# A change to a kernel

A Trainium2 kernel in raw Bass. Each change is traced through the code before it is run; then its result is given, and at the end why.

## The inputs

From the reference program:

~~~python
D_MODEL = 1024
BATCH = 1
SEQ = 512
DEPTH = 1
DEC_BATCH = 8
DEC_SEQ = 1
PAST_LEN = 256
PAGE_SIZE = 128
SSD_EXPAND = 2
D_INNER = SSD_EXPAND * D_MODEL
SSD_HEAD_DIM = 64
SSD_HEADS = D_INNER // SSD_HEAD_DIM
SSD_GROUPS = 4
SSD_HPG = SSD_HEADS // SSD_GROUPS
SSD_STATE = 128
SSD_CONV = 4
SSD_CONV_DIM = D_INNER + 2 * SSD_GROUPS * SSD_STATE
SSD_CHUNK = 128
NSA_HEADS = 16
NSA_KV_HEADS = 4
NSA_GQ = NSA_HEADS // NSA_KV_HEADS
NSA_HEAD_DIM = 64
CMP_LEN = 32
CMP_STRIDE = 16
CMP_RATIO = CMP_LEN // CMP_STRIDE
CMP_HIDDEN = 2 * NSA_HEAD_DIM
SEL_BLOCK = 64
SEL_TOPN = 16
SEL_FORCE = 1.0e4
WINDOW = 512
QUERY_BLOCK = 128
MEM_TOKENS = 256
MEM_HEADS = 4
MEM_HEAD_DIM = 256
D_FF = 2816
FFN_CONV = 3
ROPE_THETA = 10000.0
EPS = 1e-6
N_BRANCH = 3
IN_SIZES = (D_INNER, SSD_CONV_DIM, SSD_HEADS, NSA_HEADS * NSA_HEAD_DIM,
            6 * NSA_KV_HEADS * NSA_HEAD_DIM, 3 * NSA_HEADS, MEM_HEADS * MEM_HEAD_DIM,
            N_BRANCH * D_MODEL)
D_IN_PROJ = sum(IN_SIZES)
~~~

The reference program's inputs, by name, type and shape:

~~~text
x_prompt: float32 [1, 512, 1024]
x_sample: float32 [8, 1, 1024]
cache_nsa_cmp_k: float32 [1, 20, 128, 4, 64]
cache_nsa_cmp_v: float32 [1, 20, 128, 4, 64]
cache_nsa_sel_k: float32 [1, 20, 128, 4, 64]
cache_nsa_sel_v: float32 [1, 20, 128, 4, 64]
state_nsa_win_k: float32 [1, 8, 256, 4, 64]
state_nsa_win_v: float32 [1, 8, 256, 4, 64]
state_ssd_conv: float32 [1, 8, 3, 3072]
state_ssd: float32 [1, 8, 32, 64, 128]
cache_mem_k: float32 [1, 8, 256, 4, 256]
cache_mem_v: float32 [1, 8, 256, 4, 256]
state_ffn_conv: float32 [1, 8, 2, 5632]
page_table: int32 [8, 2]
mem_prompt: float32 [1, 256, 1024]
norm_mix: float32 [1, 1024]
w_in: float32 [1, 1024, 11856]
b_merge: float32 [1, 3, 1024]
ssd_conv_w: float32 [1, 4, 3072]
ssd_conv_b: float32 [1, 3072]
ssd_dt_bias: float32 [1, 32]
ssd_a_log: float32 [1, 32]
ssd_d: float32 [1, 32]
ssd_norm: float32 [1, 2048]
w_ssd_o: float32 [1, 2048, 1024]
nsa_q_norm: float32 [1, 64]
nsa_k_norm: float32 [1, 3, 64]
cmp_k_pe: float32 [1, 32, 64]
cmp_k_w1: float32 [1, 2048, 128]
cmp_k_w2: float32 [1, 128, 64]
cmp_v_pe: float32 [1, 32, 64]
cmp_v_w1: float32 [1, 2048, 128]
cmp_v_w2: float32 [1, 128, 64]
w_nsa_o: float32 [1, 1024, 1024]
mem_norm: float32 [1, 1024]
w_mem_kv: float32 [1, 1024, 2048]
mem_q_norm: float32 [1, 256]
mem_k_norm: float32 [1, 256]
w_mem_o: float32 [1, 1024, 1024]
w_out: float32 [1, 1024, 1024]
norm_ffn: float32 [1, 1024]
w_up: float32 [1, 1024, 5632]
ffn_conv_w: float32 [1, 3, 5632]
ffn_conv_b: float32 [1, 5632]
w_down: float32 [1, 2816, 1024]
~~~

## The kernel

This version passes the check below. Parts that the changes do not touch are left out, as marked.

~~~python
from contextlib import ExitStack
import numpy as np
import concourse.bass as bass
from concourse import mybir
F32 = mybir.dt.float32
F32R = mybir.dt.float32r
I32 = mybir.dt.int32
ACT = mybir.ActivationFunctionType
ALU = mybir.AluOpType
AX_X = mybir.AxisListType.X
P = 128
D_MODEL = 1024
SEQ = 512
DEC = 8
COLS = SEQ + DEC
PAST = 256
PAGE = 128
PAGES = PAST // PAGE
KC = D_MODEL // P
TT = SEQ // P
D_INNER = 2048
DI = D_INNER // P
SSD_HEADS = 32
# ... lines 24 to 29 left out
HEADS = 16
KV = 4
GQ = HEADS // KV
HD = 64
CMP_LEN = 32
CMP_STRIDE = 16
NCP = SEQ // CMP_STRIDE - 1
NCS = PAST // CMP_STRIDE - 1
# ... lines 38 to 45 left out
ROWS = DEC * HEADS
DIAG = P + HEADS
PROMPT = slice(0, SEQ)
SAMPLE = slice(SEQ, COLS)
class Order:
    def __init__(self, eng, sem):
        self.eng, self.sem, self.base, self.n = eng, sem, 0, 0
# ... lines 53 to 55 left out
    def settle(self):
        self.eng.wait_ge(self.sem, self.base + self.n)
    def enter(self, i, per, first=0):
# ... lines 59 to 63 left out
class Stage:
    taken = []
    def __init__(self, nc, ctx):
        self.nc, self.ctx = nc, ctx
    def sb(self, name, shape, dt=F32):
        return self.ctx.enter_context(self.nc.sbuf_tensor(name, shape, dt))
    def ps(self, name, shape):
        return self.ctx.enter_context(self.nc.psum_tensor(name, shape, F32))
    def sem(self, name):
        sem = self.nc.alloc_semaphore(name)
        Stage.taken.append(sem)
        return sem
    @staticmethod
    def retire_semaphores(nc):
        nc.clear_and_free_semaphores(Stage.taken)
        Stage.taken.clear()
        nc.all_engine_barrier()
# ... lines 81 to 89 left out
    def __init__(self, s, name, w_dram, raw=None, rings_of=None):
        self.w, self.kin, self.tiles = w_dram, w_dram.shape[2], w_dram.shape[0]
# ... lines 92 to 98 left out
        self.landed = [s.sem(f"{name}_landed{u}") for u in range(2)]
        self.high, self.low, self.used = s.sem(name + "_high"), s.sem(name + "_low"), s.sem(name + "_used")
        self.begun = False
    def begin(self, block, rings_from=None):
        @block.sync
        def _(sp):
            if rings_from is not None:
                sp.wait_ge(rings_from.low, rings_from.total)
            for b in range(2):
                self.load_piece(sp, 0, b)
        @block.gpsimd
        def _(pool):
            for b in range(2):
                self.write_low_of(pool, 0, b)
# ... lines 113 to 118 left out
    def load_piece(self, sp, i, b):
        t, j = b // self.per, b % self.per
        n = self.chunks(j)
        src = self.w[bass.ds(i * 2 + t, 1), :, j * KC:j * KC + n].rearrange("a p k m -> (a p) k m")
        sp.dma_start(self.raw[:, b % 2, 0:n], src).then_inc(self.landed[b % 2], 16)
    def chunks(self, j):
        return min(KC, self.kin - j * KC)
    def load(self, sp):
        for b in range(2 if self.begun else 0, 2 * self.per):
            if b >= 2:
                sp.wait_ge(self.low, b - 1)
            self.load_piece(sp, 0, b)
        with sp.Fori(1, self.tiles // 2) as i:
            for b in range(2 * self.per):
                sp.wait_ge(self.low, i * (2 * self.per) + (b - 1))
                self.load_piece(sp, i, b)
# ... lines 135 to 159 left out
    def multiply(self, pe, i, b, out, x, chunk, parts, start=True, stop=True):
# ... lines 161 to 189 left out
        block = ctx.enter_context(nc.Block())
        names = [n for n in c if n in d]
        @block.sync
        def _(sp):
            for n in range(2):
                half = slice(n * KC // 2, (n + 1) * KC // 2)
                sp.dma_start(x[:, half, :], d["x"][:, half, :]).then_inc(loaded, 16)
            for n in names:
                sp.dma_start(c[n][:], d[n]).then_inc(loaded, 16)
            sp.wait_ge(loaded, 16 * (2 + len(names)))
# ... lines 200 to 206 left out
        squared, summed, scaled = s.sem(name + "_squared"), s.sem(name + "_summed"), s.sem(name + "_scaled")
        act_order, normed, high, low = (s.sem(name + x) for x in ("_act", "_normed_k", "_high", "_low"))
        landed = s.sem(name + "_landed")
        block = ctx.enter_context(nc.Block())
# ... lines 211 to 213 left out
            def _(sp):
                for n in range(4):
                    sp.dma_start(src[:, n * QUARTER:(n + 1) * QUARTER, :],
                                 src_dram[:, n * QUARTER:(n + 1) * QUARTER, :]).then_inc(landed, 16)
# ... lines 218 to 238 left out
        def _(pe):
            for k in range(chunks):
                pe.wait_ge(squared, k + 1)
                for n, part in enumerate(parts):
                    w = part.stop - part.start
                    mm = pe.matmul(total[:, n, 0:w], ones[:, :], sq[:, k % 2, part], start=k == 0,
                                   stop=k == chunks - 1)
                mm.then_inc(summed, 1)
# ... lines 247 to 276 left out
        dve_order, stored, silu_done = s.sem("ssd_dve"), s.sem("ssd_stored"), s.sem("ssd_silu_done")
        block = ctx.enter_context(nc.Block())
        @block.sync
        def _(sp):
            steps.load(sp)
            sp.dma_start(conv_s[:], d["ssd_state_conv"]).then_inc(state_landed, 16)
            w.load(sp)
            sp.wait_ge(silu_done, XBC)
            sp.dma_start(d["out_p_conv"], tails[:]).then_inc(stored, 16)
            sp.dma_start(d["out_s_conv"], conv_s[:]).then_inc(stored, 16)
            sp.wait_ge(stored, 32)
        @block.gpsimd
        def _(pool):
            w.write_low(pool)
# ... lines 291 to 379 left out
        self.both = s.sb("dt_both", [H, 2, DEC])
# ... lines 381 to 388 left out
        self.dve_order, self.act_order, self.pe_order, self.ready, self.exped, self.expand_landed = (
            s.sem("dt_" + n) for n in ("dve", "act", "pe", "ready", "exped", "expand_landed"))
        self.expand = scratch
    def load(self, sp):
        sp.dma_start(self.expand, self.d["expand"]).then_inc(self.expand_landed, 16)
    def dve_all(self, dve):
        H = SSD_HEADS
        c, dt_raw, dxs, both, dtar, dts, dta = self.c, self.dt_raw, self.dxs, self.both, self.dtar, self.dts, self.dta
# ... lines 397 to 399 left out
        act_order, pe_order, ready, exped = self.act_order, self.pe_order, self.ready, self.exped
# ... lines 401 to 455 left out
        for n, src in enumerate((self.dts, self.dta)):
# ... lines 457 to 462 left out
        rows = self.dtar[:, :, 0, :]
# ... lines 464 to 475 left out
def scan(nc, d, c, xbct, zt, dxs, dtr, ec, wend, cdec, negcum, cumt, scratch):
    W = HPG * HEAD_P
    XC = W // P
    HC = DI // 2
# ... lines 480 to 515 left out
        turned, gained, gated, dve_order, made_r = (s.sem("sc_" + x) for x in (
            "turned", "gained", "gated", "dve", "made_r"))
        diag_ready, on_rows, outer, stepped, read_out = (s.sem("sc_" + x) for x in (
            "diag_ready", "on_rows", "outer", "stepped", "read_out"))
        landed, stored = [s.sem(f"sc_landed{u}") for u in range(TT)], [s.sem(f"sc_stored{u}") for u in range(TT)]
        sample_x, prompt_stored = s.sem("sc_sample_x"), s.sem("sc_prompt_stored")
        block = ctx.enter_context(nc.Block())
# ... lines 523 to 531 left out
            def copy(g, k):
                pos = slice(k * P, (k + 1) * P)
                pool.tensor_copy(bc[:, k % 2, 0, :], at(xbct, g + DI)[:, pos])
                pool.tensor_copy(bc[:, k % 2, 1, :], at(xbct, g + (DI + GROUPS))[:, pos])
                pool.tensor_copy(xs[:, k % 2], xbct[:, bass.ds(g * XC, XC), pos]).then_inc(copied, 1)
# ... lines 537 to 544 left out
                    ins = pool.tensor_tensor(diag[:, k % 2, n], c["ident"][:].unsqueeze(1).broadcast_to([P, G2, P]),
                                             xbct[:, first:first + G2, col].broadcast_to([P, G2, P]), ALU.mult)
# ... lines 547 to 769 left out
def gain_and_square(nc, c, zt, split, r, following):
    with ExitStack() as ctx:
# ... lines 772 to 774 left out
        squared, summed, act_order, gained, high, low = (s.sem("gn_" + x) for x in (
            "squared", "summed", "act", "gained", "high", "low"))
        block = ctx.enter_context(nc.Block())
# ... lines 778 to 796 left out
        def _(pe):
            for k in range(DI):
                pe.wait_ge(squared, k + 1)
                for m, part in enumerate(HALF_PARTS):
                    mm = pe.matmul(total[:, m, 0:HALF], c["ones"][:], sq[:, k % 2, part], start=k == 0,
                                   stop=k == DI - 1)
                mm.then_inc(summed, 1)
        @block.vector
        def _(dve):
            def split_chunk(k):
                dve.wait_ge(high, k + 1)
                dve.tensor_tensor(split[:, 1, k, :], zt[:, k, :], split[:, 0, k, :].bitcast(F32),
                                  ALU.subtract).then_inc(low, 1)
# ... lines 810 to 818 left out
def merge_branch(nc, d, c, name, n, w, src, kin, h, mixed, r, following=None):
    with ExitStack() as ctx:
# ... lines 821 to 824 left out
        pg = s.ps(name + "_pg", [P, 2, 2, 512])
        po = s.ps(name + "_po", [P, 2, 2, 512])
        gated, evacuated, dve_order, high, low = (s.sem(name + x) for x in (
            "_gated", "_evacuated", "_dve", "_src_high", "_src_low"))
        block = ctx.enter_context(nc.Block())
        @block.sync
        def _(sp):
            w.load(sp)
        @block.gpsimd
        def _(pool):
            w.write_low(pool)
        @block.tensor
        def _(pe):
            with pe.Fori(0, KC // 2) as i:
                for u in range(2):
# ... lines 840 to 842 left out
                    if whole:
                        pe.wait_ge(low, kin)
# ... lines 845 to 848 left out
        def _(act):
            act.preload_act_table(ACT.Sigmoid)
            bias = c["b_merge"][:, n * KC:(n + 1) * KC]
# ... lines 852 to 854 left out
            def turn(i, last):
                for u in range(2):
# ... lines 857 to 860 left out
                    act.activation(halves(gate[:, u, :]), pg[:, u, :, 0:HALF], ACT.Sigmoid,
                                   bias=bias[:, bass.ds(t, 1)]).then_inc(gated, 1)
# ... lines 863 to 884 left out
        if following is not None:
            following.begin(block)
NQ = HEADS // 2
NR = NQ + KV
CK, CV, SV = NR, NR + 2, NR + 4
# ... lines 890 to 896 stand in the diff
        sq = s.sb("nq_sq", [P, COLS])
        r = s.sb("nq_r", [P, COLS])
        n = s.sb("nq_n", [P, 2, COLS])
        t2 = s.sb("nq_t2", [P, COLS])
# ... lines 901 to 903 left out
        evacuated, stored, squared, summed, logged, scaled, normed, turned = (s.sem("nq_" + x) for x in (
# ... lines 905 to 907 left out
        block = ctx.enter_context(nc.Block())
        def turns(eng, turn):
            turn(0, (1,), (), False)
            with eng.Fori(1, NR // 2) as i:
                turn(i, (0, 1), (0, 1), False)
            turn(NR // 2, (0,), (0, 1), False)
            with eng.Fori(NR // 2 + 1, w.tiles // 2 - 1) as i:
                turn(i, (), (), False)
# ... lines 916 to 922 stand in the diff
            sp.dma_start(d["out_cmp"], qk[:, CK:CK + 4, :]).then_inc(stored, 16)
            sp.dma_start(d["out_v"], vt[:]).then_inc(stored, 16)
            sp.wait_ge(stored, 48)
        @block.gpsimd
        def _(pool):
            w.write_low(pool)
        @block.tensor
        def _(pe):
            def turn(i, norm, rotate, last):
                for u in range(2):
# ... lines 933 to 935 left out
                    if u in norm:
# ... lines 937 to 939 left out
                        mm.then_inc(summed, 1)
                    if u in rotate:
# ... lines 942 to 944 left out
                        mm.then_inc(turned, 1)
            turns(pe, turn)
        @block.scalar
        def _(act):
            act.preload_act_table_set("natural_log_exp_and_others")
            w.write_first(act)
            for name, table in tables.items():
                act.dma_start(table[:], d[name]).then_inc(tables_landed, 16)
            def turn(i, norm, rotate, last):
                for u in range(2):
                    t = i * 2 + u
                    if u in norm:
                        act.wait_ge(evacuated, t + 2)
                        act.activation(sq[:], at(qk, t - 1), ACT.Square).then_inc(squared, 1)
                    w.write_ahead(act, i, u, last)
                    if u in norm:
                        act.wait_ge(summed, t)
                        if rotate:
                            act.wait_ge(normed, t - 1)
                        act.activation(halves(r[:]), pss[:, :, 0:HALF], ACT.Ln, scale=1.0 / HD,
                                       bias=c["eps"][:, 0:1]).then_inc(logged, 1)
                        act.wait_ge(logged, t)
                        act.activation(r[:], r[:], ACT.Exp, scale=-0.5).then_inc(scaled, 1)
            turns(act, turn)
        @block.vector
        def _(dve):
            dve.memset(t2[:], 0.0).then_inc(evacuated, 2)
            dve.wait_ge(tables_landed, 16 * len(tables))
# ... lines 973 to 979 left out
            def rotate_tile(t, u):
                dve.wait_ge(normed, t + 1)
                dve.tensor_tensor(at(qk, t), n[:, u, :], c["cos"][:], ALU.mult).then_inc(times_cos, 1)
                dve.wait_ge(turned, t + 1)
                dve.tensor_tensor(halves(t2[:]), prt[:, :, 0:HALF], halves(c["sin"][:]), ALU.mult).then_inc(times_sin, 1)
                dve.wait_ge(times_sin, t + 1)
                dve.tensor_tensor(at(qk, t), at(qk, t), t2[:], ALU.add).then_inc(rotated, 1)
# ... lines 987 to 995 left out
            with dve.Fori(1, NR // 2) as i:
                turn(i, (0, 1), (0, 1), False)
            turn(NR // 2, (0,), (0, 1), False)
            for dst, first, stop in ((qk, NR // 2 + 1, SV // 2), (vt, SV // 2, w.tiles // 2)):
# ... lines 1000 to 1197 stand in the diff
    GROUPS_T = [[2, 3], [1], [0]]
    EV = 1 + 2 * len(GROUPS_T)
    PARTS = 1 + TT
    with ExitStack() as ctx:
        s = Stage(nc, ctx)
        qs = s.sb("ap_qs", [P, 2, SEQ])
# ... lines 1204 to 1214 left out
        copied, scored, shifted, exped = (s.sem("ap_" + x) for x in ("copied", "scored", "shifted", "exped"))
        scaled, scaled_w, turned, evacuated = (s.sem("ap_" + x) for x in ("scaled", "scaled_w", "turned", "evac"))
        summed, written, dve_order, pool_ready, windows = (s.sem("ap_" + x) for x in (
            "summed", "written", "dve", "pool_ready", "windows"))
        table = s.sb("ap_table", [1, DEC * PAGES], I32)
        table_landed, pages_landed = s.sem("ap_table_landed"), s.sem("ap_pages_landed")
        block = ctx.enter_context(nc.Block())
# ... lines 1222 to 1229 left out
        def _(sp):
            sp.dma_start(table[:], d["page_table"]).then_inc(table_landed, 16)
            sp.wait_ge(table_landed, 16)
            for q in range(DEC):
                for g in range(PAGES):
                    page = sp.value_load(table[0:1, q * PAGES + g:q * PAGES + g + 1], min_val=0,
                                         max_val=d["pool_sel_k"].shape[0] - 1)
                    sp.dma_start(kt_sel[:, :, q, g * PAGE:(g + 1) * PAGE],
                                 d["pool_sel_k"][bass.ds(page, 1)].rearrange("a p k n -> (a p) k n")
                                 ).then_inc(pages_landed, 16)
# ... lines 1240 to 1242 left out
            sp.wait_ge(pages_landed, 16 * DEC * PAGES)
        @block.gpsimd
        def _(pool):
            def copy(g, ch):
                pool.tensor_copy(qs[:, ch, :], at(qk, g + ch * GQ)[:, PROMPT]).then_inc(copied, 1)
# ... lines 1248 to 1267 left out
        def _(pe):
            ident = c["ident"]
            def score(g, u, part, first=False):
                v = g * UNITS + u
                ch, half = u // 2, slice((u % 2) * HD, (u % 2 + 1) * HD)
                if part == 0:
                    if u % 2 == 0:
                        pe.wait_ge(copied, g * 2 + (ch + 1))
                    if not first:
                        pe.wait_ge(shifted, v * 5 - 4)
# ... lines 1278 to 1438 left out
        vt = s.sb("as_vt", [P, DEC, PAGES, KV * HD])
# ... lines 1440 to 1447 left out
        table = s.sb("as_table", [1, DEC * PAGES], I32)
# ... lines 1449 to 1456 left out
        table_landed, k_landed = s.sem("as_table_landed"), s.sem("as_k_landed")
        v_landed, vw_landed = s.sem("as_v_landed"), s.sem("as_vw_landed")
        pe_order, act_order, dve_order, pool_order = (s.sem("as_" + x) for x in ("pe", "act", "dve", "pool"))
        dve_steps, shift_ready = s.sem("as_dve_steps"), s.sem("as_shift_ready")
        PE_SEL_VALUES = 6
        block = ctx.enter_context(nc.Block())
# ... lines 1463 to 1476 left out
        def _(pool):
            pool.memset(qd[:], 0.0).then_inc(pool_order, 1)
            pool.memset(pd[:], 0.0).then_inc(pool_order, 1)
# ... lines 1480 to 1600 left out
MD = D_MODEL // MEM_HEADS
HALVES = MD // P
# ... lines 1603 to 1610 left out
        evacuated, stored = s.sem("mp_evacuated"), s.sem("mp_stored")
        block = ctx.enter_context(nc.Block())
        @block.sync
        def _(sp):
            w.load(sp)
            sp.wait_ge(evacuated, 2 + 2 * MC)
            sp.dma_start(d["out_mem_v"], mkv[:, MC:2 * MC, :]).then_inc(stored, 16)
            sp.wait_ge(stored, 16)
        @block.tensor
        def _(pe):
            for first, stop, x, parts in ((0, MC, mem, (slice(0, MEM),)), (MC, turns, h, HALF_PARTS)):
                with pe.Fori(first, stop) as i:
                    for u in range(2):
                        pe.wait_ge(evacuated, i * 2 + (u + 1))
                        w.multiply(pe, i, u, lambda n: pp[:, u, n, 0:parts[n].stop - parts[n].start], x, 0, parts)
        @block.scalar
        def _(act):
            w.write_first(act)
            def turn(i, last):
                for u in range(2):
                    w.write_ahead(act, i, u, last)
            tile_loop(act, 0, turns, turn)
# ... lines 1633 to 1655 left out
        pv = s.ps("mn_pv", [P, 2, 512])
        squared, summed, logged, scaled, normed = (s.sem("mn_" + x) for x in (
            "squared", "summed", "logged", "scaled", "normed"))
        stored, rows_done, rows_out = s.sem("mn_stored"), s.sem("mn_rows"), s.sem("mn_rows_out")
        block = ctx.enter_context(nc.Block())
# ... lines 1661 to 1712 left out
        def _(sp):
            sp.wait_ge(normed, MEM_HEADS)
            sp.dma_start(d["out_mem_k"], mk).then_inc(stored, 16)
            sp.wait_ge(stored, 16)
# ... lines 1717 to 1726 left out
        scored, shifted, exped, weighted, turned, evacuated, summed, written, dve_order = (s.sem("am_" + x) for x in (
            "scored", "shifted", "exped", "weighted", "turned", "evacuated", "summed", "written", "dve"))
        block = ctx.enter_context(nc.Block())
# ... lines 1730 to 1814 left out
        landed = [s.sem(f"sm_landed{u}") for u in range(slots)]
        used, pe_order, act_order, dve_order, zeroed = (s.sem("sm_" + x) for x in ("used", "pe", "act", "dve", "zeroed"))
        dve_steps, shift_ready = s.sem("sm_dve_steps"), s.sem("sm_shift_ready")
        block = ctx.enter_context(nc.Block())
        @block.gpsimd
        def _(pool):
            pool.memset(qd[:], 0.0).then_inc(zeroed, 1)
            pool.memset(wd[:], 0.0).then_inc(zeroed, 1)
        @block.sync
        def _(sp):
            for u in range(slots):
                sp.dma_start(ring[:, u], d["mem_kv"][u]).then_inc(landed[u], 16)
            with sp.Fori(0, 2 * DEC // slots - 1) as i:
                for u in range(slots):
                    sp.wait_ge(used, i * slots + (u + 1))
                    sp.dma_start(ring[:, u], d["mem_kv"][bass.ds(i * slots + (u + slots), 1)].rearrange(
                        "a p k n -> (a p) k n")).then_inc(landed[u], 16)
# ... lines 1832 to 1906 left out
        evacuated, stored, high, low, loaded = (s.sem(name + v) for v in (
            "_evacuated", "_stored", "_src_high", "_src_low", "_loaded"))
        block = ctx.enter_context(nc.Block())
        @block.sync
        def _(sp):
            if whole:
                sp.wait_ge(low, kin)
                sp.dma_start(dst[:], again).then_inc(loaded, 16)
            w.load(sp)
            if out is not None:
                sp.wait_ge(evacuated, 2 + KC)
                sp.dma_start(out, dst[:]).then_inc(stored, 16)
                sp.wait_ge(stored, 16)
        @block.gpsimd
        def _(pool):
            w.write_low(pool)
# ... lines 1923 to 1933 left out
        def _(act):
            w.write_first(act)
            if whole:
                high_of(act, src, x, kin, high)
            def turn(i, last):
                for u in range(2):
                    w.write_ahead(act, i, u, last)
            tile_loop(act, 0, KC // 2, turn)
# ... lines 1942 to 1954 left out
def expand_ffn(nc, d, c, h, act_t, w, following):
    with ExitStack() as ctx:
# ... lines 1957 to 1964 left out
        evacuated, convolved, silued, dve_order, state_landed, stored, made, high, low = (s.sem("up_" + x) for x in (
            "evacuated", "convolved", "silued", "dve", "state_landed", "stored", "made", "out_high", "out_low"))
        PER_HALF = 1 + 1 + (FCONV - 1) + 1 + 1 + 1
        TILE = 2 * PER_HALF - 1
        block = ctx.enter_context(nc.Block())
        @block.sync
        def _(sp):
            sp.dma_start(conv_s[:], d["ffn_state"]).then_inc(state_landed, 16)
            w.load(sp)
        @block.gpsimd
        def _(pool):
            w.write_low(pool)
        @block.tensor
        def _(pe):
            with pe.Fori(0, FC // 2) as i:
                for u in range(2):
                    pe.wait_ge(evacuated, i * 2 + (u + 1))
                    for m in range(2):
                        w.multiply(pe, i, 2 * u + m, lambda n: pp[:, u, m, n, 0:HALF], h, 0, HALF_PARTS)
# ... lines 1984 to 1988 left out
            def join(t, u):
                act.wait_ge(convolved, t + 3)
                act.activation(sil[:, u, :], acc[:, u, 0, :], ACT.Silu).then_inc(silued, 1)
                act.wait_ge(made, t + 1)
                act.copy(act_t[:, 0, bass.ds(t, 1), :].rearrange("p a n -> p (a n)"), sil[:, u, :]).then_inc(high, 1)
# ... lines 1994 to 2062 left out
        def _(sp):
            sp.wait_ge(low, FC)
            sp.dma_start(d["out_p_ffn"], tails[:]).then_inc(stored, 16)
            sp.dma_start(d["out_s_ffn"], conv_s[:]).then_inc(stored, 16)
            sp.wait_ge(stored, 32)
# ... lines 2068 to 2075 left out
NSA_CONSTANTS = {
# ... lines 2077 to 2087 left out
def build_layer(nc, d):
    both = (PROMPT, SAMPLE)
    Stage.taken.clear()
    with ExitStack() as whole:
# ... lines 2092 to 2094 left out
        mixed, gates_raw = top.sb("mixed", [P, KC, COLS]), top.sb("gates_raw", [3 * HEADS, COLS])
# ... lines 2096 to 2121 left out
        with ExitStack() as ctx:
            s = Stage(nc, ctx)
            ot = s.sb("ot", [P, KC, COLS])
            with ExitStack() as inner:
                s = Stage(nc, inner)
                nsa = {n: s.sb("c_" + n, shape) for n, shape in NSA_CONSTANTS.items()}
                qk = s.sb("qk", [P, SV, COLS])
                vr = s.sb("vr", [P, TT + 1, 2 * KV * HD])
                gates, gates_s = s.sb("gates", [P, TT, 3 * HEADS]), s.sb("gates_s", [ROWS, 3])
                kct, vcp, vcs = s.sb("kct", [P, CMP_P + CMP_S]), s.sb("vcp", [P, KV, HD]), s.sb("vcs", [P, KV, HD])
# ... lines 2132 to 2139 stand in the diff
            Stage.retire_semaphores(nc)
            w = SplitWeights(Stage(nc, ctx), "mn", d["w_nsa_merge"])
            merge_branch(nc, d, c, "mn", 1, w, ot, KC, h, mixed, None)
        with ExitStack() as late:
            w_out = SplitWeights(Stage(nc, late), "po", d["w_out"])
# ... lines 2145 to 2172 left out
def tiles(w):
# ... lines 2174 to 2177 left out
def constants():
    f = np.float32
    i = np.arange(P)
    pos = np.concatenate([np.arange(SEQ), np.full(DEC, PAST)]).astype(f)
# ... lines 2182 to 2185 left out
    rotate = np.zeros((P, P), f)
# ... lines 2187 to 2195 left out
    return {
        "ident": np.eye(P, dtype=f), "ident2": np.tile(np.eye(SSD_HEADS, dtype=f), (2, 1)), "ones": np.ones((P, P), f),
# ... lines 2198 to 2208 left out
        "eps": np.full((P, 1), EPS, f),
    }
def by_pair(pool):
    lead = pool.shape[:-3]
    n = len(lead)
# ... lines 2214 to 2219 stand in the diff
    cut = np.cumsum([D_INNER, XBC * P, SSD_HEADS, HEADS * HD, 6 * KV * HD, 3 * HEADS, D_MODEL])
    wz, wxbc, wdt, wq, wkv, wg, wqm, wm = np.split(f["w_in"], cut, axis=1)
    order = [2 * GQ * ch + GQ * par + g for ch in range(2) for g in range(GQ) for par in range(2)]
    wq = wq.reshape(D_MODEL, HEADS, HD)[:, order].reshape(D_MODEL, HEADS * HD)
    w_nsa_o = f["w_nsa_o"].reshape(HEADS, HD, D_MODEL)[order].reshape(HEADS * HD, D_MODEL)
    ck, cv, sk, sv, wk, wv = np.split(wkv, 6, axis=1)
    first = np.zeros((D_MODEL, 2 * P), np.float32)
# ... lines 2227 to 2239 left out
    a = {
# ... lines 2241 to 2244 left out
        "w_qk": tiles(np.concatenate([wq, sk, wk, ck, cv, sv, wv], axis=1)),
        "w_nsa_merge": np.concatenate([tiles(merge[1]), tiles(w_nsa_o)], axis=2),
        "w_mkv_qm": tiles(np.concatenate([f["w_mem_kv"], wqm], axis=1)),
        "w_mem_merge": np.concatenate([tiles(merge[2]), tiles(f["w_mem_o"])], axis=2),
        "w_out": tiles(f["w_out"]),
# ... lines 2250 to 2256 stand in the diff
        "win_v": win_v.reshape(DEC, PAGES, P, KV * HD).transpose(2, 0, 1, 3),
        "win_k_rows": win_k.reshape(DEC, -1), "win_v_rows": win_v.reshape(DEC, -1),
        "cmp_w1": np.stack([f[n].reshape(CMP_LEN // 2, P, P).transpose(1, 0, 2) for n in ("cmp_k_w1", "cmp_v_w1")], 1),
        "cmp_w2": np.stack([np.tile(f[n], (1, 2)) for n in ("cmp_k_w2", "cmp_v_w2")], 1),
        "cmp_pe": np.stack([p.reshape(CMP_LEN // 2, P).T for p in pe], 1),
# ... lines 2262 to 2304 left out
    for n, shape in OUTPUTS.items():
        d[n] = nc.dram_tensor(n, shape, F32, kind="ExternalOutput").ap()
    d["gates_turn"] = nc.dram_tensor("gates_turn", [DEC, 3 * HEADS], F32, kind="Internal").ap()
# ... lines 2308 to 2316 left out
~~~

## The check

Each version is built for the chip and then run in the instruction-level simulator with its race detector on. The run must end, and the outputs must be finite and agree with the reference within bounds. A version can fail by a data race, a semaphore race, a deadlock, NaN or inf, wrong values, a read of memory that it has not written, or a refusal by the build. The simulator fills memory that was never written with NaN and refuses most reads of bytes that still belong to an earlier tile.

## Change 1, to the kernel above

~~~diff
--- before.py
+++ after.py
@@ -890,7 +890,24 @@
 CMP_P = KV * NCP
 CMP_S = KV * DEC * NCS
 QK_SCALE = HD ** -0.5
-def project_nsa(nc, d, c, h, qk, vt, tables):
+class CompressedPages:
+    def __init__(self, s, d):
+        self.d = d
+        self.rows = s.sb("cp_rows", [P, 2, DEC * PAGES, KV, CMP_STRIDE // 2, PAGE // CMP_STRIDE])
+        self.table = s.sb("cp_table", [1, DEC * PAGES], I32)
+        self.table_landed = s.sem("cp_table_landed")
+        self.landed = [s.sem("cp_landed_" + x) for x in "kv"]
+    def load_table(self, sp):
+        sp.dma_start(self.table[:], self.d["page_table"]).then_inc(self.table_landed, 16)
+    def load(self, sp, n):
+        if n == 0:
+            sp.wait_ge(self.table_landed, 16)
+        pools = [self.d["pool_cmp_" + x] for x in "kv"]
+        page = sp.value_load(self.table[0:1, n:n + 1], min_val=0, max_val=pools[0].shape[0] - 1)
+        for kind, pool in enumerate(pools):
+            sp.dma_start(self.rows[:, kind, n], pool[bass.ds(page, 1)].rearrange("a p k l n -> (a p) k l n")
+                         ).then_inc(self.landed[kind], 16)
+def project_nsa(nc, d, c, h, qk, vt, tables, pages):
     with ExitStack() as ctx:
         s = Stage(nc, ctx)
         w = SplitWeights(s, "nq", d["w_qk"])
@@ -916,7 +933,14 @@
             turn(w.tiles // 2 - 1, (), (), True)
         @block.sync
         def _(sp):
-            w.load(sp)
+            pages.load_table(sp)
+            for b in range(2):
+                w.load_piece(sp, 0, b)
+            for t in range(2, w.tiles):
+                sp.wait_ge(w.low, t - 1)
+                w.load_piece(sp, t // 2, t % 2)
+                if t - 2 < DEC * PAGES:
+                    pages.load(sp, t - 2)
             sp.wait_ge(rotated, NR)
             sp.dma_start(d["out_k"], qk[:, NQ:NR, :]).then_inc(stored, 16)
             sp.wait_ge(evacuated, 2 + w.tiles)
@@ -1000,198 +1024,188 @@
                 with dve.Fori(first, stop) as i:
                     for u in range(2):
                         evacuate(i, u, dst, (i - (first if dst is vt else 0)) * 2 + u)
-def turn_rows(d, c, s, block, vt, gates_raw, vr, gates, gates_s):
+def compress_rows(nc, d, c, qk, kct, vcp, vcs, vt, gates_raw, vr, gates, gates_s, pages, scratch):
+    LANES = CMP_STRIDE // 2
+    STEP = KV * (SEQ // CMP_STRIDE) + 2
+    ROW = LANES * STEP + SEQ // CMP_STRIDE
+    CHUNKS = PAST // CMP_STRIDE
     G = 3 * HEADS
-    gs = s.sb("tr_gs", [DEC, G])
-    pv = s.ps("tr_pv", [P, 2, 512])
-    pg = s.ps("tr_pg", [P, TT + 1, G])
-    rows_done, rows_out, gates_done, gates_out, stored = (s.sem("tr_" + x) for x in (
-        "rows_done", "rows_out", "gates_done", "gates_out", "stored"))
-    parts = [(slice(i * P, (i + 1) * P), P) for i in range(TT)] + [(SAMPLE, DEC)]
-    @block.tensor
-    def _(pe):
-        for i, (part, m) in enumerate(parts):
-            mm = pe.transpose(pg[0:m, i, :], gates_raw[:, part], c["ident"][0:G, 0:G])
-        mm.then_inc(gates_done, 1)
-        for i, (part, m) in enumerate(parts):
-            if i >= 2:
-                pe.wait_ge(rows_out, i)
-            for k in range(4):
-                mm = pe.transpose(pv[0:m, i % 2, k * P:(k + 1) * P], vt[:, k, part], c["ident"][:])
-            mm.then_inc(rows_done, 1)
-    @block.scalar
-    def _(act):
-        act.preload_act_table(ACT.Sigmoid)
-        act.wait_ge(gates_done, 1)
-        act.activation(gs[:], pg[0:DEC, TT, :], ACT.Sigmoid).then_inc(gates_out, 1)
-        act.activation(gates[:], pg[:, 0:TT, :], ACT.Sigmoid)
-        act.wait_ge(gates_out, 1)
-        act.dma_start(d["gates_turn"], gs[:]).then_inc(stored, 16)
-        act.wait_ge(stored, 16)
-        act.dma_start(gates_s[:], d["gates_turn"].rearrange("s (h b) -> (s h) b", b=3)).then_inc(stored, 16)
-    @block.vector
-    def _(dve):
-        dve.memset(vr[:, TT, :], 0.0).then_inc(rows_out, 1)
-        dve.wait_ge(rows_out, 1)
-        for i, (part, m) in enumerate(parts):
-            dve.wait_ge(rows_done, i + 1)
-            dve.tensor_copy(vr[0:m, i, :], pv[0:m, i % 2, :]).then_inc(rows_out, 1)
-    return stored
-def compress_rows(nc, d, c, qk, kct, vcp, vcs, vt, gates_raw, vr, gates, gates_s):
-    PAIRS = CMP_LEN // 2
+    PW = CMP_P + NCP
     NP_ALL = CMP_P + CMP_S
     with ExitStack() as ctx:
         s = Stage(nc, ctx)
-        tp = s.sb("cm_tp", [P, KV, SEQ])
-        ts = s.sb("cm_ts", [P, 2, KV, DEC // 2, PAST])
-        w1 = s.sb("cm_w1", [P, 2, PAIRS, P])
+        flat = scratch[:].rearrange("p a b -> p (a b)")[:, 0:2 * ROW].rearrange("p (k n) -> p k n", k=2)
+        w1 = s.sb("cm_w1", [P, 2, 2 * LANES, P])
         w2 = s.sb("cm_w2", [P, 2, 2 * HD])
-        pos = s.sb("cm_pos", [P, 2, PAIRS])
+        pos = s.sb("cm_pos", [P, 2, 2 * LANES])
         pb = s.sb("cm_pb", [P, 2])
-        hid = s.sb("cm_hid", [P, NP_ALL])
+        hid = [s.sb("cm_hid" + x, [P, NP_ALL]) for x in "kv"]
         r = s.sb("cm_r", [P, NP_ALL])
         n = s.sb("cm_n", [P, NP_ALL])
         t2 = s.sb("cm_t2", [P, NP_ALL])
-        table = s.sb("cm_table", [1, DEC * PAGES], I32)
-        php = s.ps("cm_php", [P, 512])
-        phs = s.ps("cm_phs", [P, 512])
-        ppe = php[:, 510:512]
+        gs = s.sb("tr_gs", [DEC, G])
+        firsts = [x[:, 0:KV * DEC * CHUNKS].rearrange("p (k s n) -> p k s n", k=KV, s=DEC) for x in (n, t2)]
+        php0 = s.ps("cm_php", [P, 512])
+        pha = s.ps("cm_pha", [P, 2, 512])
+        phb = s.ps("cm_phb", [P, 2, 512])
         pa = s.ps("cm_pa", [P, 2, 512])
         pv = s.ps("cm_pv", [P, 2, KV, HD])
-        w_landed, table_landed, half_used = s.sem("cm_w_landed"), s.sem("cm_table"), s.sem("cm_half_used")
-        pages_landed = [s.sem(f"cm_pages{u}") for u in range(2)]
+        php = [x[:, 0:PW] for x in (php0, pv[:].rearrange("p a k n -> p (a k n)"))]
+        pg = pv[:].rearrange("p a k n -> p (a k n)")[:, 0:(TT + 1) * G].rearrange("p (i g) -> p i g", g=G)
+        w_landed, w2_landed, laid = [s.sem(f"cm_w_landed{u}") for u in range(2)], s.sem("cm_w2_landed"), s.sem("cm_laid")
+        turned = [s.sem(f"cm_turned{u}") for u in range(2)]
+        summed, moved, joined, hidden = (s.sem("cm_" + x) for x in ("summed", "moved", "joined", "hidden"))
         products, act_order, dve_order = s.sem("cm_products"), s.sem("cm_act"), s.sem("cm_dve")
-        turned = [s.sem(f"cm_turned{u}") for u in range(2)]
-        shifted = s.sem("cm_shifted")
+        rows_done, rows_out, gates_done, gates_out, gates_laid = (s.sem("tr_" + x) for x in (
+            "rows_done", "rows_out", "gates_done", "gates_out", "stored"))
         block = ctx.enter_context(nc.Block())
         parts = ((0, CMP_P), (CMP_P, NP_ALL))
+        rows = [(slice(i * P, (i + 1) * P), P) for i in range(TT)] + [(SAMPLE, DEC)]
+        def lanes(kind):
+            return flat[:, kind, 0:LANES * STEP].rearrange("p (l x) -> p l x", l=LANES)
+        def lay_rows(eng, kind, par):
+            for kv in range(KV):
+                src = qk[(kv % 2) * HD:(kv % 2 + 1) * HD, CK + 2 * kind + kv // 2, PROMPT].rearrange(
+                    "p (n l two) -> p l n two", l=LANES, two=2)[:, :, :, par]
+                ins = eng.tensor_copy(lanes(kind)[par * HD:(par + 1) * HD, :, kv * 32:(kv + 1) * 32], src)
+            ins.then_inc(turned[par], 1)
         @block.sync
         def _(sp):
-            sp.dma_start(table[:], d["page_table"]).then_inc(table_landed, 16)
-            sp.dma_start(w1[:], d["cmp_w1"]).then_inc(w_landed, 16)
-            sp.dma_start(w2[:], d["cmp_w2"]).then_inc(w_landed, 16)
-            sp.dma_start(pos[:], d["cmp_pe"]).then_inc(w_landed, 16)
-            sp.wait_ge(table_landed, 16)
-            for kind, name in enumerate(("pool_cmp_k", "pool_cmp_v")):
-                for q in range(DEC):
-                    part, qq = q // (DEC // 2), q % (DEC // 2)
-                    if kind and qq == 0:
-                        sp.wait_ge(half_used, part + 1)
-                    for g in range(PAGES):
-                        page = sp.value_load(table[0:1, q * PAGES + g:q * PAGES + g + 1], min_val=0,
-                                             max_val=d[name].shape[0] - 1)
-                        src = d[name][bass.ds(page, 1)].rearrange("a p k n -> (a p) k n")
-                        lo = g * PAGE
-                        sp.dma_start(ts[0:HD, part, :, qq, lo:lo + PAGE], src).then_inc(pages_landed[part], 16)
-                        skip = 1 if g == 0 else 0
-                        sp.dma_start(ts[HD:P, part, :, qq, lo - 1 + skip:lo - 1 + PAGE],
-                                     src[:, :, skip:PAGE]).then_inc(pages_landed[part], 16)
-        def turn_rows_under(eng, kind, half):
-            for kv in range(KV):
-                rows = slice((kv % 2) * HD, (kv % 2 + 1) * HD)
-                last = eng.tensor_copy(tp[half * HD:(half + 1) * HD, kv, 0:SEQ - half],
-                                       qk[rows, CK + 2 * kind + kv // 2, half:SEQ])
-            last.then_inc(turned[half], 1)
-        gates_laid = turn_rows(d, c, s, block, vt, gates_raw, vr, gates, gates_s)
+            sp.dma_start(pos[:], d["cmp_pe"]).then_inc(laid, 16)
+            for kind in range(2):
+                sp.dma_start(w1[:, kind], d["cmp_w1"][:, kind]).then_inc(w_landed[kind], 16)
+            sp.dma_start(w2[:], d["cmp_w2"]).then_inc(w2_landed, 16)
+            sp.wait_ge(gates_laid, 32)
         @block.gpsimd
         def _(pool):
+            pool.memset(flat[:, :, LANES * STEP:], 0.0).then_inc(turned[0], 1)
             for kind in range(2):
-                if kind:
-                    pool.wait_ge(half_used, 1)
-                turn_rows_under(pool, kind, 0)
+                lay_rows(pool, kind, 0)
         @block.tensor
         def _(pe):
-            pe.wait_ge(w_landed, 48)
+            for i, (part, m) in enumerate(rows):
+                mm = pe.transpose(pg[0:m, i, :], gates_raw[:, part], c["ident"][0:G, 0:G])
+            mm.then_inc(gates_done, 1)
+            for i, (part, m) in enumerate(rows):
+                if i >= 2:
+                    pe.wait_ge(rows_out, i)
+                for k in range(4):
+                    mm = pe.transpose(pa[0:m, i % 2, k * P:(k + 1) * P], vt[:, k, part], c["ident"][:])
+                mm.then_inc(rows_done, 1)
             for kind in range(2):
-                pe.wait_ge(turned[0], kind + 1)
-                pe.wait_ge(turned[1], kind + 1)
-                for l in range(PAIRS):
-                    pe.matmul(php[:, 0:CMP_P], w1[:, kind, l, :],
-                              tp[:, :, 2 * l:2 * l + CMP_STRIDE * (NCP - 1) + 1:CMP_STRIDE],
-                              start=l == 0, stop=l == PAIRS - 1)
-                for part in range(2):
-                    pe.wait_ge(pages_landed[part], 16 * DEC * PAGES * (kind + 1))
-                    out = phs[:, 0:CMP_S].rearrange("p (k s) -> p k s", k=KV)[
-                        :, :, part * (DEC // 2) * NCS:(part + 1) * (DEC // 2) * NCS]
-                    for l in range(PAIRS):
-                        mm = pe.matmul(out, w1[:, kind, l, :],
-                                       ts[:, part, :, :, 2 * l:2 * l + CMP_STRIDE * (NCS - 1) + 1:CMP_STRIDE].rearrange(
-                                           "p k s n -> p (k s) n"),
-                                       start=l == 0, stop=l == PAIRS - 1)
-                    mm.then_inc(half_used, 1)
-                for l in range(PAIRS):
-                    mm = pe.matmul(ppe[:, kind:kind + 1], w1[:, kind, l, :], pos[:, kind, l:l + 1], start=l == 0,
-                                   stop=l == PAIRS - 1)
-                mm.then_inc(products, 1)
-                pe.wait_ge(act_order, 3 * (kind + 1) if kind == 0 else 3 + 3 + 3)
-                if kind == 0:
-                    for m, (a, b) in enumerate(parts):
-                        mm = pe.matmul(pa[:, m, 0:b - a], w2[:, 0, :], hid[:, a:b], start=True, stop=True)
-                    mm.then_inc(products, 1)
-                    pe.wait_ge(act_order, 4)
-                    pe.wait_ge(dve_order, 1)
-                    for m, (a, b) in enumerate(parts):
-                        mm = pe.matmul(pa[:, m, 0:b - a], c["head_ones"][:], r[:, a:b], start=True, stop=True)
-                    mm.then_inc(products, 1)
-                    pe.wait_ge(dve_order, 2)
-                    for m, (a, b) in enumerate(parts):
-                        mm = pe.matmul(pa[:, m, 0:b - a], c["rotate"][:], n[:, a:b], start=True, stop=True)
-                    mm.then_inc(products, 1)
-                else:
-                    for kv in range(KV):
-                        pe.matmul(pv[0:NCP, 0, kv, :], hid[:, kv * NCP:(kv + 1) * NCP], w2[:, 1, 0:HD], start=True,
-                                  stop=True)
-                    for kv in range(KV):
-                        a = CMP_P + kv * DEC * NCS
-                        mm = pe.matmul(pv[0:DEC * NCS, 1, kv, :], hid[:, a:a + DEC * NCS], w2[:, 1, 0:HD],
-                                       start=True, stop=True)
-                    mm.then_inc(products, 1)
+                pe.wait_ge(w_landed[kind], 16)
+                if kind:
+                    pe.wait_ge(gates_out, 2)
+                pe.wait_ge(turned[0], kind + 2)
+                pe.wait_ge(turned[1], kind + 2)
+                for l in range(LANES):
+                    for half in range(2):
+                        x = flat[:, kind, l * STEP + half:l * STEP + half + (KV + 1) * 32].rearrange(
+                            "p (a n) -> p a n", a=KV + 1)[:, :, 0:NCP]
+                        pe.matmul(php[kind], w1[:, kind, half * LANES + l, :], x, start=l + half == 0,
+                                  stop=l + half == LANES)
+                pe.wait_ge(pages.landed[kind], 16 * DEC * PAGES)
+                for half, out in enumerate((pha, phb)):
+                    for l in range(LANES):
+                        mm = pe.matmul(out[:, kind, :], w1[:, kind, half * LANES + l, :], pages.rows[:, kind, :, :, l, :],
+                                       start=l == 0, stop=l == LANES - 1)
+                    mm.then_inc(summed, 1)
+            pe.wait_ge(w2_landed, 16)
+            pe.wait_ge(hidden, 2)
+            pe.wait_ge(rows_out, 1 + len(rows))
+            for m, (a, b) in enumerate(parts):
+                mm = pe.matmul(pa[:, m, 0:b - a], w2[:, 0, :], hid[0][:, a:b], start=True, stop=True)
+            mm.then_inc(products, 1)
+            pe.wait_ge(hidden, 4)
+            for kv in range(KV):
+                pe.matmul(pv[0:NCP, 0, kv, :], hid[1][:, kv * NCP:(kv + 1) * NCP], w2[:, 1, 0:HD], start=True, stop=True)
+            for kv in range(KV):
+                a = CMP_P + kv * DEC * NCS
+                mm = pe.matmul(pv[0:DEC * NCS, 1, kv, :], hid[1][:, a:a + DEC * NCS], w2[:, 1, 0:HD], start=True,
+                               stop=True)
+            mm.then_inc(products, 1)
+            pe.wait_ge(act_order, 1)
+            pe.wait_ge(dve_order, 1)
+            for m, (a, b) in enumerate(parts):
+                mm = pe.matmul(pa[:, m, 0:b - a], c["head_ones"][:], r[:, a:b], start=True, stop=True)
+            mm.then_inc(products, 1)
+            pe.wait_ge(dve_order, 2)
+            for m, (a, b) in enumerate(parts):
+                mm = pe.matmul(pa[:, m, 0:b - a], c["rotate"][:], n[:, a:b], start=True, stop=True)
+            mm.then_inc(products, 1)
         @block.scalar
         def _(act):
-            o = Order(act, act_order)
+            act.preload_act_table(ACT.Sigmoid)
+            act.wait_ge(gates_done, 1)
+            act.activation(gs[:], pg[0:DEC, TT, :], ACT.Sigmoid).then_inc(gates_out, 1)
+            act.activation(gates[:], pg[:, 0:TT, :], ACT.Sigmoid).then_inc(gates_out, 1)
+            act.wait_ge(gates_out, 1)
+            act.dma_start(d["gates_turn"], gs[:]).then_inc(gates_laid, 16)
+            act.wait_ge(gates_laid, 16)
+            act.dma_start(gates_s[:], d["gates_turn"].rearrange("s (h b) -> (s h) b", b=3)).then_inc(gates_laid, 16)
             act.preload_act_table(ACT.Silu)
             for kind in range(2):
-                act.wait_ge(products, 1 if kind == 0 else 5)
-                o(act.activation(pb[:, kind:kind + 1], ppe[:, kind:kind + 1], ACT.Copy))
-                o.settle()
-                o(act.activation(hid[:, 0:CMP_P], php[:, 0:CMP_P], ACT.Silu, bias=pb[:, kind:kind + 1]))
-                o(act.activation(hid[:, CMP_P:], phs[:, 0:CMP_S], ACT.Silu, bias=pb[:, kind:kind + 1]))
-                if kind == 0:
-                    act.wait_ge(products, 2)
-                    act.activation(r[:, 0:CMP_P], pa[:, 0, 0:CMP_P], ACT.Square)
-                    o(act.activation(r[:, CMP_P:], pa[:, 1, 0:CMP_S], ACT.Square))
-                    act.wait_ge(products, 3)
-                    act.activation(r[:, 0:CMP_P], pa[:, 0, 0:CMP_P], ACT.Ln, scale=1.0 / HD, bias=c["eps"][:, 0:1])
-                    o(act.activation(r[:, CMP_P:], pa[:, 1, 0:CMP_S], ACT.Ln, scale=1.0 / HD, bias=c["eps"][:, 0:1]))
-                    o.settle()
-                    o(act.activation(r[:], r[:], ACT.Exp, scale=-0.5))
+                act.wait_ge(summed, 2 * kind + 1)
+                out = firsts[kind].rearrange("p k s (g n) -> p (s g) k n", g=PAGES)
+                act.activation(pb[:, kind:kind + 1], php[kind][:, CMP_P:CMP_P + 1], ACT.Copy)
+                act.copy(out, pha[:, kind, :].rearrange("p (x k n) -> p x k n", x=DEC * PAGES, k=KV)).then_inc(moved, 1)
+                act.wait_ge(moved, kind + 1)
+                act.activation(hid[kind][:, 0:CMP_P], php[kind][:, 0:CMP_P], ACT.Silu,
+                               bias=pb[:, kind:kind + 1]).then_inc(hidden, 1)
+                act.wait_ge(joined, kind + 1)
+                act.activation(hid[kind][:, CMP_P:].rearrange("p (k s n) -> p k s n", k=KV, s=DEC),
+                               firsts[kind][:, :, :, 0:NCS], ACT.Silu, bias=pb[:, kind:kind + 1]).then_inc(hidden, 1)
+            act.wait_ge(products, 1)
+            act.activation(r[:, 0:CMP_P], pa[:, 0, 0:CMP_P], ACT.Square)
+            act.activation(r[:, CMP_P:], pa[:, 1, 0:CMP_S], ACT.Square).then_inc(act_order, 1)
+            act.wait_ge(products, 3)
+            act.activation(r[:, 0:CMP_P], pa[:, 0, 0:CMP_P], ACT.Ln, scale=1.0 / HD, bias=c["eps"][:, 0:1])
+            act.activation(r[:, CMP_P:], pa[:, 1, 0:CMP_S], ACT.Ln, scale=1.0 / HD,
+                           bias=c["eps"][:, 0:1]).then_inc(act_order, 1)
+            act.wait_ge(act_order, 2)
+            act.activation(r[:], r[:], ACT.Exp, scale=-0.5).then_inc(act_order, 1)
         @block.vector
         def _(dve):
-            o = Order(dve, dve_order)
             gain = c["cmp_gain"][:, 0:1]
-            turn_rows_under(dve, 0, 1)
-            dve.wait_ge(half_used, 1)
-            turn_rows_under(dve, 1, 1)
+            dve.memset(vr[:, TT, :], 0.0).then_inc(rows_out, 1)
+            lay_rows(dve, 0, 1)
+            dve.wait_ge(laid, 16)
+            for kind in range(2):
+                ins = dve.tensor_copy(lanes(kind)[:, :, KV * 32:KV * 32 + 2],
+                                      pos[:, kind, :].rearrange("p (a l) -> p l a", a=2))
+            ins.then_inc(turned[1], 1)
+            dve.wait_ge(rows_out, 1)
+            for i, (part, m) in enumerate(rows):
+                dve.wait_ge(rows_done, i + 1)
+                dve.tensor_copy(vr[0:m, i, :], pa[0:m, i % 2, :]).then_inc(rows_out, 1)
+            lay_rows(dve, 1, 1)
+            def join(kind):
+                dve.wait_ge(moved, kind + 1)
+                dve.wait_ge(summed, 2 * kind + 2)
+                second = phb[:, kind, :].rearrange("p (s g k n) -> p s g k n", s=DEC, g=PAGES, k=KV)
+                first = firsts[kind].rearrange("p k s n -> p s k n")
+                half = CHUNKS // PAGES
+                dve.tensor_tensor(first[:, :, :, 0:half - 1], first[:, :, :, 0:half - 1], second[:, :, 0, :, 1:half], ALU.add)
+                dve.tensor_tensor(first[:, :, :, half - 1:CHUNKS - 1], first[:, :, :, half - 1:CHUNKS - 1],
+                                  second[:, :, 1], ALU.add).then_inc(joined, 1)
+            join(0)
+            join(1)
+            dve.wait_ge(products, 1)
+            dve.tensor_copy(n[:, 0:CMP_P], pa[:, 0, 0:CMP_P])
+            dve.tensor_copy(n[:, CMP_P:], pa[:, 1, 0:CMP_S]).then_inc(dve_order, 1)
             dve.wait_ge(products, 2)
-            dve.wait_ge(act_order, 4)
-            dve.tensor_copy(n[:, 0:CMP_P], pa[:, 0, 0:CMP_P])
-            o(dve.tensor_copy(n[:, CMP_P:], pa[:, 1, 0:CMP_S]))
-            dve.wait_ge(act_order, 6)
-            dve.wait_ge(dve_order, 1)
-            o(dve.scalar_tensor_tensor(out=n[:], in0=n[:], scalar=gain, in1=r[:], op0=ALU.mult, op1=ALU.mult))
-            o.settle()
-            dve.wait_ge(products, 4)
-            o(dve.tensor_tensor(t2[:, 0:CMP_P], pa[:, 0, 0:CMP_P], c["cmp_sin"][:, 0:CMP_P], ALU.mult))
-            o(dve.tensor_tensor(t2[:, CMP_P:], pa[:, 1, 0:CMP_S], c["cmp_sin"][:, CMP_P:], ALU.mult))
-            o(dve.tensor_tensor(n[:], n[:], c["cmp_cos"][:], ALU.mult))
-            o.settle()
-            dve.tensor_tensor(kct[:], n[:], t2[:], ALU.add)
-            dve.wait_ge(products, 6)
             dve.tensor_copy(vcp[0:NCP], pv[0:NCP, 0])
             dve.tensor_copy(vcs[0:DEC * NCS], pv[0:DEC * NCS, 1])
-        @block.sync
-        def _(sp):
-            sp.wait_ge(gates_laid, 32)
+            dve.wait_ge(act_order, 3)
+            dve.wait_ge(dve_order, 1)
+            dve.scalar_tensor_tensor(out=n[:], in0=n[:], scalar=gain, in1=r[:], op0=ALU.mult,
+                                     op1=ALU.mult).then_inc(dve_order, 1)
+            dve.wait_ge(products, 4)
+            dve.tensor_tensor(t2[:, 0:CMP_P], pa[:, 0, 0:CMP_P], c["cmp_sin"][:, 0:CMP_P], ALU.mult)
+            dve.tensor_tensor(t2[:, CMP_P:], pa[:, 1, 0:CMP_S], c["cmp_sin"][:, CMP_P:], ALU.mult)
+            dve.tensor_tensor(n[:], n[:], c["cmp_cos"][:], ALU.mult).then_inc(dve_order, 1)
+            dve.wait_ge(dve_order, 3)
+            dve.tensor_tensor(kct[:], n[:], t2[:], ALU.add)
 def attend_prompt(nc, d, c, qk, vr, gates, kct, vcp, ot, kt_sel):
     UNITS = KV
     BLOCKS = [(kb, i) for kb in range(TT) for i in range(kb, TT)]
@@ -2132,8 +2146,9 @@
                 c.update(nsa)
                 with ExitStack() as rows:
                     vt = Stage(nc, rows).sb("vt", [P, 4, COLS])
-                    project_nsa(nc, d, c, h, qk, vt, nsa)
-                    compress_rows(nc, d, c, qk, kct, vcp, vcs, vt, gates_raw, vr, gates, gates_s)
+                    pages = CompressedPages(Stage(nc, rows), d)
+                    project_nsa(nc, d, c, h, qk, vt, nsa, pages)
+                    compress_rows(nc, d, c, qk, kct, vcp, vcs, vt, gates_raw, vr, gates, gates_s, pages, ot)
                 kt_sel = Stage(nc, inner).sb("kt_sel", [P, 2, DEC, PAST + 1])
                 attend_prompt(nc, d, c, qk, vr, gates, kct, vcp, ot, kt_sel)
                 attend_sample_nsa(nc, d, c, qk, vr, gates_s, kct, vcs, ot, kt_sel)
@@ -2214,6 +2229,9 @@
     a = pool.reshape(lead + (pool.shape[-3], KV // 2, 2, HD))
     a = a.transpose(tuple(range(n)) + (n + 2, n + 3, n + 1, n))
     return a.reshape(lead + (P, KV // 2, pool.shape[-3]))
+def by_lane(pool):
+    a = pool.reshape(-1, PAGE // CMP_STRIDE, CMP_STRIDE // 2, 2, KV, HD).transpose(0, 3, 5, 4, 2, 1)
+    return a.reshape(-1, P, KV, CMP_STRIDE // 2, PAGE // CMP_STRIDE)
 def lay_out(v):
     f = {n: np.asarray(a)[0] if np.asarray(a).ndim and n not in (
         "x_prompt", "x_sample", "page_table", "mem_prompt") else np.asarray(a) for n, a in v.items()}
@@ -2250,7 +2268,7 @@
         "w_up": np.concatenate([tiles(f["w_up"][:, :D_FF]), tiles(f["w_up"][:, D_FF:])], axis=2),
         "w_down": tiles(f["w_down"]),
         "ssd_state": state, "ssd_state_conv": conv, "ffn_state": ffn.reshape(P, FC, 2, DEC * FCONV),
-        "pool_cmp_k": f["cache_nsa_cmp_k"].transpose(0, 3, 2, 1), "pool_cmp_v": f["cache_nsa_cmp_v"].transpose(0, 3, 2, 1),
+        "pool_cmp_k": by_lane(f["cache_nsa_cmp_k"]), "pool_cmp_v": by_lane(f["cache_nsa_cmp_v"]),
         "pool_sel_k": by_pair(f["cache_nsa_sel_k"]),
         "pool_sel_v": f["cache_nsa_sel_v"].reshape(-1, PAGE, KV * HD),
         "win_k": by_pair(win_k).transpose(1, 2, 0, 3),
~~~

### Trace

1. Inventory, in diff order.
 - `CompressedPages`: `cp_rows` [128,2,16,4,8,8], `cp_table`, three semaphores, and page loads through `value_load`.
 - `project_nsa`: `w.load(sp)` becomes an unrolled loop with a page load after each of the weight pieces 2 to 17.
 - `compress_rows`: `turn_rows` is folded in. `tp`, `ts` and the table go; `flat` over `ot`, two `hid`, `firsts` over `n` and `t2`, and banks `php0`, `pha`, `phb` come, while `pa`, `pv` stay. All semaphores and waits are rewritten.
 - Call site: `pages` and `ot` are passed.
 - `by_lane` and the two pool inputs change layout.

2. Weight loop. `w_qk` has 1024+6·256 = 2560 columns, so 20 tiles with one piece each (kin 8, KC 8). The old wait was `low >= i*2 + (b-1)`; with t = 2i+b it is t-1, as in the new line. t=2 waits for 1 and loads slot 0; t=3 waits for 2 and uses slot 1; t=19 waits for 18. Pages n = 0..15 go with t = 2..17, so all 16 are loaded. `landed[kind]` reaches 256, and PE waits for `16 * DEC * PAGES` = 256, the full total, so no partial count can pass.

3. Is the page layout right? `by_lane` gives (page, two, hd, kv, l, n), and the reshape gives [page,128,4,8,8]. Each DMA destination `rows[:, kind, n]` is [128,4,8,8]. The moving operand `rows[:, kind, :, :, l, :]` has 16·4·8 = 512 columns, exactly one bank. The layout agrees on both sides.

4. Space. Old compress tiles: 8192+32768+16384+1024+128+8+9664+64+192 = 68424 bytes. The new set there is smaller: 32832 of pages plus about 30 KB. In `project_nsa` the pages add 32832 to 10400 of printed tiles plus the weight buffers, whose lines are left out. With raw, high and low at 8192 each that is 67808. The complete total cannot be formed; nothing printed shows an overflow.

5. PSUM space: 1+2+2+2+1 = 8 banks. `pv` is 2·4·64 = 512 fp32, which also holds `php[1]` (155 columns) and `pg` (240).

6. Does `flat` contain only written bytes where it is read? STEP = 130, ROW = 1072, and 2·1072 = 2144 of 4160 elements. At l=7, half=1 the slice is 911..1071; the memset covers 1040..1071. Lane columns 0..127 come from `lay_rows` (Pool par 0, DVE par 1), and 128..129 from `pos`. Output column 124 reads `pos` half 0 or 1, as `pb` needs. `turned[0]` goes 1 (memset), 2, 3; `turned[1]` goes 1, 2 (pos), 3. PE waits for 2 and then 3 on both. Start is only at l+half=0, and stop only at l=7, half=1. This part holds.

7. Shared bank `pv`. PE writes `pg`, and ACT reads it twice, with `gates_out` going to 2. PE reaches `php[1]` only behind `pe.wait_ge(gates_out, 2)`. The later value products in `pv` stand behind `hidden >= 4`, after both ACT reads of `php[1]`. Closed.

8. Row transposes in `pa`. At i=2, `rows_out >= 2` means that the memset and copy 0 are done; at i=4 it means copy 2. The reuse of `pa` for products stands behind `rows_out >= 6`. DVE lays kind 0 before the rows, and PE issues all rows before kind 0, so no cycle arises.

9. Chunk sums. `summed` goes 1, 2, 3, 4. ACT moves `pha[:, kind]` at 2·kind+1, while PE may write `phb[:, kind]`, which is a different bank. `moved` covers `pb` as well. DVE joins at `moved >= kind+1` and `summed >= 2*kind+2`: chunks 0..6 add second 1..7 of page 0, and chunks 7..14 add all 8 of page 1. The patterns have three free dims and one PSUM input. ACT rereads after `joined`. DVE overwrites `n` only after `products >= 1`, which follows `hidden >= 2`. `t2` is rewritten after products 4, which follows `hidden >= 4`. Sound.

10. The key products in `pa`. PE raises `products` to 1. ACT then runs:
 `act.wait_ge(products, 1)`, `act.activation(r[:, 0:CMP_P], pa[:, 0, 0:CMP_P], ACT.Square)`, and the same for `pa[:, 1]`.
 DVE runs: `dve.wait_ge(products, 1)`, `dve.tensor_copy(n[:, 0:CMP_P], pa[:, 0, 0:CMP_P])`, and then `pa[:, 1]`.
 Is there an order between these readers? ACT's `act_order` 1 comes after its Squares, and DVE does not wait for it until `act_order >= 3`, after its copies. `dve_order` 1 is awaited by PE and DVE, not by ACT. `joined` 2 precedes both, but orders nothing between Square and copy. So nothing separates them. The removed code had `dve.wait_ge(act_order, 4)` directly before these copies, which put them after the Squares. The Trainium skill's page on PSUM states that ScalarE and VectorE on one bank and quadrant collide, reads against reads included, even with no byte written.

11. Can they meet in time? After join(1), DVE goes straight to copies of 124 and 480 columns, while ACT first does the sample Silu on `hid[1]` and then the Squares. DVE may be in `pa[:, 1]` when ACT starts `pa[:, 0]`, and the gap to ACT's second Square is short. Overlap is possible rather than certain; an order-based detector needs no overlap.

12. The remaining chain. PE's `head_ones` product waits for `act_order` 1 and `dve_order` 1. Ln follows products 3, and Exp gives `act_order` 3. The gain gives `dve_order` 2, and the rotation gives products 4. The cosine product gives `dve_order` 3, and then comes the sum. The `pv` copies wait for products 2. `gates_laid` goes 16, then 32, with the second DMA behind the first wait. No fault is seen.

13. Weighing. Arithmetic, counts, aliasing and space show no fault. The one open place is `pa` banks 0 and 1, read by ACT and DVE after the same `products >= 1` with the old separating wait removed. That forecasts a PSUM bank conflict. The remaining doubt is whether two reads are reported when they do not overlap in time.

Verdict before the run: it fails with a data race (chance of passing: 42 in 100).

### Result

The version failed with a data race.

~~~text
PsumBankConflict: PSUM bank conflict (core 0): Activation READ(cm_pa) and the earlier DVE READ(cm_pa) both use PSUM bank 5, partitions 0-31, and nothing orders them: the earlier instruction is DVE instruction #715 and engine Activation is only synchronized with DVE instructions through #714.
Prior Instruction I-5746 : DVE TensorCopy wait:S[cm_products]>=1 out=[dt.float32@cm_n_set:[[604, 128], [1, 124]]] in=[dt.float32@cm_pa_set:[[1024, 128], [1, 124]]] 
Current Instruction I-5705 : ACT Activation wait:S[cm_products]>=1 out=[dt.float32@cm_r_set:[[604, 128], [1, 124]]] in=[dt.float32@cm_pa_set:[[1024, 128], [1, 124]], 0, 1, 0] func=ActivationFunctionType.Square 
~~~

## Trying a fix

Step 10 found this fault: the message pairs the ACT Square of `cm_pa` with DVE copy #715, both on `cm_products` >= 1, in PSUM bank 5, the first bank of `pa`. The copies need `act_order` 1, which ACT raises on its second Square.

~~~diff
--- before.py
+++ after.py
@@ -1192,4 +1192,5 @@
             join(1)
             dve.wait_ge(products, 1)
+            dve.wait_ge(act_order, 1)
             dve.tensor_copy(n[:, 0:CMP_P], pa[:, 0, 0:CMP_P])
             dve.tensor_copy(n[:, CMP_P:], pa[:, 1, 0:CMP_S]).then_inc(dve_order, 1)
~~~

`act_order` 1 comes with the second Square, so both DVE copies follow both ACT reads. No cycle arises: the Squares need `joined` 2, which DVE raises earlier, and `products` 1. The later `pa` reads are separated through `products` 3 and 4, and the `pv` reads through `hidden` 4. No count or size changes. The remaining risk is a second fault in the rewritten waits or in left-out lines. Chance of passing: 90 in 100.

The patched version passed the check.

The run confirms that the one added wait orders both pairs of reads in `pa`, without a deadlock, in the simulator; the patched version was not run on a chip. The patch cures the fault. It gives up the overlap of DVE's copies with ACT's Squares, and the copy of the first bank now waits for the second bank's Square as well. The opposite order, ACT waiting for `dve_order` 1 before its Squares, would also serve.

## Why change 1 failed

The rule comes from the Trainium skill's page on PSUM: ScalarE and VectorE must not be in one bank and quadrant at once, reads against reads included. Before the change, `dve.wait_ge(act_order, 4)` protected the copies. A chip is exposed too: the page measured overlapping ScalarE and VectorE reads as `PSUM_COLLISION` with mostly wrong reader data. Whether the two overlap in this kernel was not run.

The trace in hindsight. The forecast was right, and step 10 decided it. Recounting the 20 weight tiles, 16 pages, 8 banks, 68424 and 67808 bytes, and the `turned`, `rows_out`, `summed` and `products` values gives the same numbers. One number in step 6 is off by one: at l=7, half=1 the slice is `911:1071`, so its last element is 1070, and the memset still covers it. Step 4 rested partly on left-out weight buffers and said so. The result settles the doubt left in step 13: the checker reports two reads that nothing orders. The patched version keeps the page loads, `by_lane`, the chunk sums and the `flat` layout, so its pass supports steps 2, 3, 6 and 9 within the simulator.

To carry over. When a rewrite renumbers semaphores between ScalarE and VectorE, list every pair of accesses, one by each engine, that touch the same PSUM bank and quadrant, whatever counts they wait on, and find the wait that orders them, even if neither writes the bank.
